# A change to a kernel

A Trainium2 kernel in raw Bass. Each change is traced through the code before it is run; then its result is given, and at the end why.

## The inputs

From the reference program:

~~~python
D_MODEL = 2048
BATCH = 1
SEQ = 256
DEPTH = 1
D_FF = 5632
CONV_WIDTH = 1024
CONV_K = 3
N_HEADS = 16
N_KV = 4
GROUP = N_HEADS // N_KV
HEAD_DIM = 64
ATTN_WIDTH = N_HEADS * HEAD_DIM
MIX_WIDTH = CONV_WIDTH + ATTN_WIDTH
KV_WIDTH = N_KV * HEAD_DIM
CMP_BLOCK = 32
CMP_STRIDE = 16
CMP_HIDDEN = 256
SLC_BLOCK = 64
SLC_TOPK = 16
N_LOCAL = 2
WINDOW = 512
Q_BLOCK = 128
N_GATES = 3
ROPE_THETA = 10000.0
EPS = 1e-6
NEG = -1e30
FORCE = 1e9
IN_WIDTH = 3 * CONV_WIDTH + ATTN_WIDTH + 6 * KV_WIDTH + N_GATES * N_HEADS
kernel_name = "hybrid_conv_nsa_macaron"
_drawn_inputs = setup_inputs
def setup_inputs(seed: int = 0) -> dict:
    key = jax.random.key(seed)
    ks = jax.random.split(key, 24)
    f32 = jnp.float32
    nrm = lambda k, shape, scale: (jax.random.normal(k, shape, f32) * scale)
    gain = lambda k, n: 1.0 + 0.02 * jax.random.normal(k, (DEPTH, n), f32)
    L = DEPTH
    return {
        "x": jax.random.normal(ks[0], (BATCH, SEQ, D_MODEL), f32),
        "ffn1_norm": gain(ks[1], D_MODEL),
        "ffn1_wg": nrm(ks[2], (L, D_MODEL, D_FF), D_MODEL ** -0.5),
        "ffn1_wu": nrm(ks[3], (L, D_MODEL, D_FF), D_MODEL ** -0.5),
        "ffn1_wd": nrm(ks[4], (L, D_FF, D_MODEL), D_FF ** -0.5),
        "mix_norm": gain(ks[5], D_MODEL),
        "w_in": nrm(ks[6], (L, D_MODEL, IN_WIDTH), D_MODEL ** -0.5),
        "conv_w": nrm(ks[7], (L, CONV_K, CONV_WIDTH), CONV_K ** -0.5),
        "cmp_k_w1": nrm(ks[8], (L, CMP_BLOCK, HEAD_DIM, CMP_HIDDEN), (CMP_BLOCK * HEAD_DIM) ** -0.5),
        "cmp_k_w2": nrm(ks[9], (L, CMP_HIDDEN, HEAD_DIM), CMP_HIDDEN ** -0.5),
        "cmp_k_pe": nrm(ks[10], (L, CMP_BLOCK, HEAD_DIM), 0.1),
        "cmp_v_w1": nrm(ks[11], (L, CMP_BLOCK, HEAD_DIM, CMP_HIDDEN), (CMP_BLOCK * HEAD_DIM) ** -0.5),
        "cmp_v_w2": nrm(ks[12], (L, CMP_HIDDEN, HEAD_DIM), CMP_HIDDEN ** -0.5),
        "cmp_v_pe": nrm(ks[13], (L, CMP_BLOCK, HEAD_DIM), 0.1),
        "conv_out_norm": gain(ks[14], CONV_WIDTH),
        "attn_out_norm": gain(ks[15], ATTN_WIDTH),
        "w_out": nrm(ks[16], (L, MIX_WIDTH, D_MODEL), MIX_WIDTH ** -0.5),
        "ffn2_norm": gain(ks[17], D_MODEL),
        "ffn2_wg": nrm(ks[18], (L, D_MODEL, D_FF), D_MODEL ** -0.5),
        "ffn2_wu": nrm(ks[19], (L, D_MODEL, D_FF), D_MODEL ** -0.5),
        "ffn2_wd": nrm(ks[20], (L, D_FF, D_MODEL), D_FF ** -0.5),
        "final_norm": 1.0 + 0.02 * jax.random.normal(ks[21], (D_MODEL,), f32),
    }
def setup_inputs(seed=0):
    import zlib
    import numpy as np
    out = dict(_drawn_inputs(seed))
    spreads = {}
    factors = {'ffn1_norm': 5.03,
     'cmp_k_pe': 5.458,
     'conv_out_norm': 5.827,
     'attn_out_norm': 5.85,
     'ffn2_norm': 8.0,
     'final_norm': 2.747}
    for name, (base, spread) in spreads.items():
        noise = np.random.default_rng([zlib.crc32(name.encode()), seed]).standard_normal(out[name].shape)
        drawn = base * np.exp(spread * noise) if base else spread * noise
        out[name] = __import__('jax').numpy.asarray(drawn.astype(out[name].dtype))
    for name, factor in factors.items():
        out[name] = (out[name] * factor).astype(out[name].dtype)
    return out
~~~

## The kernel

This version passes the check below. Parts that the changes do not touch are left out, as marked.

~~~python
import concourse.bass as bass
from concourse import mybir
from contextlib import ExitStack
F32 = mybir.dt.float32
F32R = mybir.dt.float32r
BF16 = mybir.dt.bfloat16
ALU = mybir.AluOpType
ACT = mybir.ActivationFunctionType
AX = mybir.AxisListType
P = 128
TOK = 256
NT = TOK // P
DM = 2048
FF = 5632
CH = 512
KD = DM // P
KF = FF // P
NFC = FF // CH
NDC = DM // CH
# ... lines 20 to 36 left out
PARTN = [6, 5]
# ... lines 38 to 146 left out
RS_FFN1, RS_MIX, RS_CONV, RS_ATT, RS_FFN2, RS_FINAL = range(6)
# ... lines 148 to 184 left out
def count(c, i=None, per=0):
    return c if i is None else i * per + c
def build_program(nc, a, out):
    USE, EXTRA, seen = mixer_banks()
    X_USE = {4: (0, NDC, seen[4]), 5: (0, NDC, seen[5])}
    def operand_use(which, b, n):
        return X_USE[4 + b][which] + n
    rows = lambda w: w.rearrange("(k p) n -> p k n", p=P)
    wg = [rows(a["ffn1_wg"][0]), rows(a["ffn2_wg"][0])]
    wu = [rows(a["ffn1_wu"][0]), rows(a["ffn2_wu"][0])]
    wd = [rows(a["ffn1_wd"][0]), rows(a["ffn2_wd"][0])]
    w_in = rows(a["w_in"][0])
    w_out = rows(a["w_out"][0])
    w1 = [a[f"cmp_{n}_w1"][0].rearrange("(k l) d f -> (l d) k f", l=2) for n in "kv"]
    w2 = [a[f"cmp_{n}_w2"][0].rearrange("(k p) d -> p k d", p=P) for n in "kv"]
    x_in = a["x"][0].rearrange("(t p) d -> p t d", p=P)
    y_out = out[0].rearrange("(t p) d -> p t d", p=P)
    x_parked = nc.dram_tensor("x_parked", (NT, P, DM), F32, kind="Internal").ap().rearrange("t p d -> p t d")
    at = [(nc.sbuf_base + 63) // 64 * 64]
    limit = nc.sbuf_usable_end
    def sb(name, shape, dt=F32):
        size = 2 if dt == BF16 else 4
        for n in shape[1:]:
            size *= n
        t = nc.alloc_sbuf_tensor_at(name, shape, dt, offset=at[0])
        at[0] += (size + 31) // 32 * 32
        assert at[0] <= limit, (name, at[0], limit)
        return t
    consts = sb("consts", [P, NCONST])
    vec_rows = sb("vec_rows", [P, P])
    vecs = sb("vecs", [P, NVEC])
    ident_b = sb("ident_b", [P, P], BF16)
    causal_b = sb("causal_b", [P, 2, P], BF16)
    cmask_b = sb("cmask_b", [P, NT, HEADS, NCP], BF16)
    w2k = sb("w2k", [P, 2, 2, HD])
    w2v = sb("w2v", [P, 2, HD])
    ssq = sb("ssq", [P, 6, NT, NDC])
    var = sb("var", [P, 6, NT])
    rs = sb("rs", [P, 6, NT])
    junk = sb("junk", [P, CH], BF16)
    x_at = at[0]
    x = sb("x", [P, NT, DM])
    raw = sb("raw", [P, SLOTS, GK, CH])
    w_hi = sb("w_hi", [P, SLOTS, GK, CH], F32R)
    w_lo = sb("w_lo", [P, SLOTS, GK, CH], F32R)
    h_at = at[0]
    hT_hi = sb("hT_hi", [P, KD, TOK], F32R)
    hT_lo = sb("hT_lo", [P, KD, TOK], F32R)
    zone = at[0]
    at[0] = h_at
    g_fin = sb("g_fin", [P, DM])
    at[0] = h_at + 4 * KD * TOK
    y_fin = sb("y_fin", [P, NT, DM])
    at[0] = zone
    guT_hi = sb("guT_hi", [P, 4 * PARTN[0], TOK], F32R)
    guT_lo = sb("guT_lo", [P, 4 * PARTN[0], TOK], F32R)
    wt_hi = sb("wt_hi", [P, 4, CH], F32R)
    wt_at = at[0]
    wt_lo = sb("wt_lo", [P, 4, CH], F32R)
    gs_hi = sb("gs_hi", [P, QUADS[0], 4, P], F32R)
    gs_at = at[0]
    gs_lo = sb("gs_lo", [P, QUADS[0], 4, P], F32R)
    hs_hi = sb("hs_hi", [P, 3, 4, P], F32R)
    hs_at = at[0]
    hs_lo = sb("hs_lo", [P, 3, 4, P], F32R)
    gu = sb("gu", [P, NT, CH])
    sq_at = at[0]
    gu_sq = sb("gu_sq", [P, NT, CH])
    gu_raw = sb("gu_raw", [P, NT, QB, CH // QB])
    at[0] = wt_at
    wt = sb("wt", [P, 4, CH])
    at[0] = gs_at
    gs = sb("gs", [P, QUADS[0], 4, P])
    at[0] = hs_at
    hs = sb("hs", [P, 3, 4, P])
    at[0] = sq_at
    z = sb("z", [P, 2, CH])
    at[0] = sq_at
    h_sum = sb("h_sum", [P, 3, CH])
    at[0] = zone
    p_cc = sb("p_cc", [P, NT, CH])
    p_q = sb("p_q", [P, NT, CONV])
    kv_at = at[0]
    p_kv = sb("p_kv", [P, NT, 2, KV, 2, HD])
    p_h = sb("p_h", [P, NT, CONV])
    p_b = sb("p_b", [P, NT, CONV])
    u_at = at[0]
    uT = sb("uT", [P, CT, TOK + 2])
    blk_at = at[0]
    pT_hi = sb("pT_hi", [P, GRP, CH], F32R)
    pT_lo = sb("pT_lo", [P, GRP, CH], F32R)
    k_at = at[0]
    k_hi = sb("k_hi", [P, KV, 2, TOK], F32R)
    k_lo = sb("k_lo", [P, KV, 2, TOK], F32R)
    prob_at = at[0]
    prob = sb("prob", [P, 2, GRP, CH])
    scr = sb("scr", [P, CONV])
    hid = scr[:, :].rearrange("p (a n) -> p a n", a=2)
    shifted = sb("shifted", [P, 2, P])
    pc = sb("pc", [P, NT, HEADS, NCP])
    den = sb("den", [P, NT, HEADS, 3])
    mins = sb("mins", [P, 2 * HEADS, 2])
    sums = sb("sums", [P, 2 * HEADS, 2])
    gate = sb("gate", [P, NT, HEADS, 3])
    cmin = sb("cmin", [P, NT, HEADS])
    csum = sb("csum", [P, NT, HEADS])
    top = at[0]
    yT = p_q[:, :, :].rearrange("p t (k m) -> p (t k) m", m=TOK)
    blk_f = p_b[:, :, :].rearrange("p t (k m) -> p (t k) m", m=P)
    kvd = p_h[:, :, :].rearrange("p t (v j d) -> p t v j d", v=2, j=KV)
    kT2 = uT[:, :, 0:TOK].rearrange("p (v j) t -> p v j t", v=2)
    at[0] = x_at
    q_st = sb("q_st", [P, HEADS // 2, 2, TOK], F32R)
    at[0] = kv_at
    v_st = sb("v_st", [P, NT, 2, KV, 2, HD], F32R)
    at[0] = blk_at
    p_kvc = sb("p_kvc", [P, NT, CH])
    at[0] = blk_at
    blk_st = sb("blk_st", [P, KD, 2, 2, KV * NCP], F32R)
    at[0] = blk_at
    aT_hi = sb("aT_hi", [P, CT, TOK], F32R)
    aT_lo = sb("aT_lo", [P, CT, TOK], F32R)
    at[0] = k_at
    ycT_hi = sb("ycT_hi", [P, CT, TOK], F32R)
    ycT_lo = sb("ycT_lo", [P, CT, TOK], F32R)
    at[0] = prob_at
    w_gate = sb("w_gate", [P, KD, NG])
    wg_st = sb("wg_st", [P, KD, 2, NG], F32R)
    gT = sb("gT", [P, TOK])
    at[0] = prob_at
    k_rot = sb("k_rot", [P, NT, 2, KV * HD])
    at[0] = prob_at + 8 * CONV
    qT = sb("qT", [P, 8, TOK])
    at[0] = prob_at
    att_sq = sb("att_sq", [P, CT, TOK])
    at[0] = u_at
    hidkT = sb("hidkT", [P, 2, KV * NCP])
    hidvT = sb("hidvT", [P, 2, KV, GRP, NCP])
    kcT = sb("kcT", [P, 2, 2, NCP])
    vcb = sb("vcb", [P, 2, GRP, HD])
    pcT = sb("pcT", [P, NT, 2, P])
    assert at[0] <= blk_at
    at[0] = top
# ... lines 328 to 336 left out
    with ctx:
# ... lines 338 to 371 left out
        gu_moved = sem("gu_moved")
# ... lines 373 to 379 left out
        hs_full = sem("hs_full")
# ... lines 381 to 605 left out
        def _(pe):
# ... lines 607 to 662 left out
            def job(c, n, hi, lo, pair, i=None, per=0, after={}, before={}, ends=True, start=0):
                for j in range(start, n):
# ... lines 665 to 667 left out
                    for f in after.get(j, ()):
# ... lines 669 to 714 left out
            def x_operand(which, j):
                pe.wait_ge(free[4 + j % 2], operand_use(which, j % 2, j // 2) + 1)
# ... lines 717 to 724 left out
            def ffn(f):
# ... lines 726 to 734 left out
                for p, (kind, q) in enumerate(FIRST):
                    if kind in (GATE, UP) and q not in ready:
                        x_operand(which, q)
# ... lines 738 to 782 left out
                def down(part):
# ... lines 784 to 787 left out
                    late = [g for g, (_, _, _, q) in enumerate(order) if q >= 2 * PARTN[part] - 2][0]
                    pe.wait_ge(silu_done, 2 * chunks_done)
                    pe.wait_ge(gu_lo, chunks_done - 1)
                    for g, (h, p, kind, q) in enumerate(order):
                        if g == late:
# ... lines 793 to 999 left out
            def mixer():
                after = {}
                def put(c, *fs):
                    after.setdefault(c, []).extend(fs)
# ... lines 1004 to 1029 left out
                for (job, j), c in AT.items():
                    n = job[-1]
                    if job[0] == "in":
# ... lines 1033 to 1038 left out
                        if n == 0:
                            x_operand(1, j)
# ... lines 1041 to 1062 left out
                    for f in after.get(c, ()):
# ... lines 1064 to 1071 left out
        def _(act):
# ... lines 1073 to 1080 left out
            def vectors():
# ... lines 1082 to 1096 left out
            def job(c, n, i=None, per=0, after={}, start=0):
                for j in range(start, n):
                    hi(c + j, i, per)
                    for f in after.get(j, ()):
# ... lines 1101 to 1109 left out
            def x_operand(which, n, b=None):
                vec0 = (V_FFN1, V_MIX, V_FFN2)[which]
                for b in range(2) if b is None else (b,):
                    scaled_operand(hT_hi, 4 * n + 2 * b, vec0, [(4 + b, operand_use(which, b, n))])
# ... lines 1114 to 1122 left out
            def root(phase):
                act.wait_ge(var_done, phase + 1)
                act.activation(var[:, phase, :], var[:, phase, :], ACT.Sqrt).then_inc(root_done, 1)
# ... lines 1126 to 1130 left out
                s = c % SLOTS
                act.wait_ge(landed[s], landed_value(c, i, CHUNK_SLOTS))
                act.wait_ge(group_done, count(c - SLOTS + 1, i, CHUNK_SLOTS))
                act.activation(w_hi[:, s, 1, :], raw[:, s, 1, :], ACT.Copy).then_inc(hi_ready, 1)
            def slot(f, c, kind, i=None):
                if kind == PAIR2:
                    hi_pair2(c, i)
                    wt_high(f, c - 1, 1, i)
                else:
                    hi(c, i, CHUNK_SLOTS)
                    if kind == PAIR:
                        wt_high(f, c, 0, i)
            def product1_copy(f, key, last, i=None):
                job = job_no(f, key)
                act.wait_ge(pair_done, count(pair_no(f, last) + 1, i, PAIRS))
                if job:
                    act.wait_ge(prod_used, count(job, i, 1))
                act.activation(z[:, 0, :], ps[:, PROD1, :], ACT.Copy).then_inc(prod1_copied, 1)
            def hs_high(f, late):
                sl = slice(0, 1) if late else slice(1, 3)
                act.wait_ge(hs_ready, 2 * f + late + 1)
                act.activation(hs_hi[:, sl, :, :], hs[:, sl, :, :], ACT.Copy).then_inc(hs_hi_ready, 1)
            def silu(f, n, i=None, tiles=range(NT)):
                if n == 0:
                    act.wait_ge(rs_done, (RS_FFN2 if f else RS_FFN1) + 1)
                else:
                    act.wait_ge(gu_squares, count(NFC * f + n, i, 1))
                for t in tiles:
                    act.wait_ge(gate_added, count(2 * (NFC * f + n) + t + 1, i, 2))
                    act.activation(gu[:, t, :], ps[:, t, :], ACT.Silu,
                                   scale=rs[:, RS_FFN2 if f else RS_FFN1, t:t + 1]).then_inc(silu_done, 1)
            def late_silu(f, n, t):
                if t == 0:
                    product1_copy(f, n, FFN0[f] + chunk_slot(n) + chunk_pairs(n)[-1])
                silu(f, n, tiles=(t,))
            def gu_operand(f, n, i=None):
                act.wait_ge(gu_moved, count(16 * QB * QB * (NFC * f + n + 1), i, 16 * QB * QB))
                part = int(n >= PART0[1])
                k = 4 * (n - PART0[part])
                dst = guT_hi[:, k:k + 4, :] if i is None else guT_hi[:, bass.ds(i * 4 + k, 4), :]
                act.activation(dst.rearrange("p k (g s) -> p k g s", s=SQ),
                               gu_raw[:, :, :, :].rearrange("p t a (k s) -> p k (t a) s", s=SQ),
                               ACT.Copy).then_inc(gu_hi, 1)
            def gs_high(n, quad, i=None):
                q = n - PART0[int(n >= PART0[1])]
                if quad is not None:
                    act.wait_ge(gs_ready, count(quad + 1, i, 1))
                    dst, src = [buf[:, q, :, :] if i is None else buf[:, bass.ds(i + q, 1), :, :].rearrange(
                        "p q s t -> p (q s) t") for buf in (gs_hi, gs)]
                    act.activation(dst, src, ACT.Copy).then_inc(gs_hi_ready, 1)
            def ffn(f):
                c = FFN0[f]
                phase = RS_FFN2 if f else RS_FFN1
                if f == 0:
                    def x_ready(n):
                        act.wait_ge(x_landed[n], 16)
                        if n == 0:
                            act.wait_ge(x_half_landed, 16)
                            act.wait_ge(warm_done, 2)
                    sq = [lambda n=n: square(RS_FFN1, n, lambda: x_ready(n)) for n in range(NDC)]
# ... lines 1191 to 1201 stand in the diff
                    for g in after.get(p, ()):
                        g()
                def chunk(n, i=None):
                    c = FFN0[f] + chunk_slot(n)
                    gu_at = 9 if n in THREE else 12
                    for p, (kind, _) in enumerate(chunk_table(n)):
# ... lines 1208 to 1213 stand in the diff
                            if p == gu_at:
                                gu_operand(f, n - 1, i)
                            if p == gu_at + 1:
                                gs_high(n - 1, quad_no(f, n - 1), i)
                        if n == PART0[1] and p == 0:
                            product1_copy(f, ("down", 0, 1), c - HALF[0] + last_pair(0, 1))
                        if p == 14 and n not in LATE:
                            product1_copy(f, n, c + chunk_pairs(n)[-1], i)
                        if p == 15 and n not in LATE:
                            silu(f, n, i, tiles=(0,))
                def down(part):
                    c = FFN0[f] + down_slot(part)
                    n_last = PART0[part] + PARTN[part] - 1
                    copies = {h * HALF[part] + left_end(part, h) + 2: h for h in range(NDC // 2)}
                    for g, (h, p, kind, _) in enumerate(down_job(part)):
                        slot(f, c + g, kind)
                        if n_last in LATE and g < NT:
                            late_silu(f, n_last, g)
                        if g == (12 if part == 0 else 10):
                            gu_operand(f, n_last)
                        if g in copies:
                            h1 = copies[g]
                            product1_copy(f, ("down", part, h1), c + h1 * HALF[part] + last_pair(part, h1))
                        if part == 1:
                            for n, g1 in enumerate((23, 25, 39)):
                                if g == g1 and (f or n < 2):
                                    x_square(RS_FINAL if f else RS_MIX, n, resid(R_FFN2B if f else R_FFN1B, n))
                            if f == 0 and g == X0_AT + 4:
                                x_operand(1, 0)
                for n in range(1, PARTN[0]):
                    chunk(n)
                down(0)
                for n in range(PART0[1], NFC):
                    chunk(n)
                down(1)
            def projected(jb):
                act.wait_ge(group_done, done("in", jb))
                if jb == 0:
                    act.wait_ge(rs_done, RS_MIX + 1)
                if jb == CB_UP:
                    act.wait_ge(blk_lo_ready, 2)
                if jb == CC_LO:
                    act.wait_ge(u_ready, 2)
                for t in range(NT):
                    src = ps[:, 2 * (jb % 2) + t, :]
                    if jb in (Q0, Q1):
                        dst = p_q[:, t, (jb - Q0) * CH:(jb - Q0) * CH + CH].rearrange("p (r two d) -> p two r d",
                                                                                       r=GRP, two=2)
                        src = src.rearrange("p (two r d) -> p two r d", r=GRP, two=2)
                    elif jb in (KS, KW):
                        dst = p_kv[:, t, jb - KS, :, :, :].rearrange("p j s d -> p s j d")
                        src = src.rearrange("p (s j d) -> p s j d", s=2, j=KV)
                    else:
                        buf, half = {KC: (p_kvc, 0), CC_UP: (p_cc, 0), CH_UP: (p_h, 1), CB_UP: (p_b, 1),
                                     CC_LO: (p_cc, 0), CB_LO: (p_b, 0)}[jb]
                        dst = buf[:, t, half * CH:half * CH + CH]
                    act.activation(dst, src, ACT.Copy, scale=rs[:, RS_MIX, t:t + 1]).then_inc(proj_done, 1)
            def q_operand(n):
                bank, u = USE["q", n]
                act.wait_ge(full[bank], u + 1)
# ... lines 1274 to 1413 left out
            def mixer():
                after = {}
                def put(c, *fs):
                    after.setdefault(c, []).extend(fs)
                put(MIX0, lambda: x_square(RS_MIX, NDC - 2, resid(R_FFN1B, NDC - 2)))
                put(MIX0 + 2, lambda: x_operand(1, 1))
                put(MIX0 + 4, lambda: x_operand(1, 2))
                put(MIX0 + 2, lambda: x_square(RS_MIX, NDC - 1, resid(R_FFN1B, NDC - 1)))
                put(MIX0 + 4, gate_w_load)
                put(MIX0 + 6, lambda: root(RS_MIX))
                put(MIX0 + 6, lambda: x_operand(1, NDC - 1))
# ... lines 1425 to 1468 left out
                put(o + 8, lambda: root(RS_CONV))
                put(o + 13, lambda: root(RS_ATT))
# ... lines 1471 to 1473 left out
                for n in range(NDC - 1):
                    put(AT[("out", NDC + n + 1), 3], lambda n=n: x_operand(2, n))
                    put(AT[("out", NDC + n + 1), 3] + 1, lambda n=n: x_square(RS_FFN2, n, resid(R_ATT, n)))
                return after
# ... lines 1478 to 1493 left out
            for t in range(NT):
                act.wait_ge(resid_done, resid(R_FFN2B, NDC - 1) - NT + t + 1)
                act.activation(junk[:, :], x[:, t, DM - CH:DM], ACT.Square,
# ... lines 1497 to 1500 left out
                act.activation(v, v, ACT.Sqrt, scale=1.0 / DM,
# ... lines 1502 to 1510 left out
        def _(dve):
# ... lines 1512 to 1532 left out
            def job(c, n, i=None, per=0, after={}, start=0):
                for j in range(start, n):
                    lo(c + j, i, per)
                    for f in after.get(j, ()):
                        f()
            OP_X = {0: 0, 1: 2 * NDC, 2: 2 * (2 * NDC)}
            def scaled_operand(hi_t, lo_t, tile0, vec0, banks, op0):
                for b, bank in enumerate(banks):
                    dve.wait_ge(operand_hi, op0 + b + 1)
                    for kk in range(2):
                        k = tile0 + 2 * b + kk
                        ins = stt(out=lo_t[:, k, :], in0=ps[:, bank, kk * TOK:kk * TOK + TOK],
                                  scalar=vecs[:, vec0 + k:vec0 + k + 1], in1=hi_t[:, k, :].bitcast(F32),
                                  op0=ALU.mult, op1=ALU.subtract)
                    ins.then_inc(free[bank], 1)
            def x_operand(which, n, b=None):
                vec0 = (V_FFN1, V_MIX, V_FFN2)[which]
                for b in range(2) if b is None else (b,):
                    scaled_operand(hT_hi, hT_lo, 4 * n + 2 * b, vec0, (4 + b,), OP_X[which] + 2 * n + b)
            def variance(phase, width, ssq_count, cols=NDC):
                dve.wait_ge(ssq_done, ssq_count)
                if cols > 1:
                    seq(nc.vector.tensor_reduce(var[:, phase, :], ssq[:, phase, :, 0:cols], axis=AX.X, op=ALU.add))
                    src = var[:, phase, :]
                else:
                    src = ssq[:, phase, :, 0]
                nc.vector.tensor_scalar(var[:, phase, :], src, 1.0 / width, EPS, ALU.mult,
                                        ALU.add).then_inc(var_done, 1)
            def inverse_root(phase):
                dve.wait_ge(root_done, phase + 1)
                nc.vector.reciprocal(rs[:, phase, :], var[:, phase, :]).then_inc(rs_done, 1)
                dve.wait_ge(rs_done, phase + 1)
            def weight_sums(f, c, i=None):
                s, no = c % SLOTS, pair_no(f, c)
                for u in range(2):
                    dve.wait_ge(landed[s + u], landed_value(c + u, i, CHUNK_SLOTS))
                if no:
                    dve.wait_ge(pair_done, count(no, i, PAIRS))
                w = raw[:, s:s + 2, :, :].rearrange("p u k n -> p (u k) n")
                tt(wt[:, T1:T3 + 1, :], w[:, 2, :].unsqueeze(1).to_broadcast([P, 2, CH]), w[:, 0::3, :],
                   ALU.subtract).then_inc(t1_ready, 1)
                dve.wait_ge(t1_ready, count(no + 1, i, PAIRS))
                tt(wt[:, T2, :], w[:, 3, :], wt[:, T1, :], ALU.subtract).then_inc(t2_ready, 1)
                dve.wait_ge(t2_ready, count(no + 1, i, PAIRS))
                tt(wt[:, T4, :], w[:, 1, :], wt[:, T2, :], ALU.subtract).then_inc(t_ready, 1)
            def wt_low(f, c, half, i=None):
                dve.wait_ge(t_hi_ready, count(2 * pair_no(f, c) + half + 1, i, 2 * PAIRS))
                sl = slice(2 * half, 2 * half + 2)
                tt(wt_lo[:, sl, :], wt[:, sl, :], wt_hi[:, sl, :].bitcast(F32),
                   ALU.subtract).then_inc(t_lo_ready, 1)
            def slot(f, c, kind, i=None):
                if kind == PAIR2:
                    s = c % SLOTS
                    dve.wait_ge(hi_ready, count(c + 1, i, CHUNK_SLOTS))
                    tt(w_lo[:, s, 1, :], raw[:, s, 1, :], w_hi[:, s, 1, :].bitcast(F32),
                       ALU.subtract).then_inc(lo_ready, 1)
                    wt_low(f, c - 1, 1, i)
                else:
                    lo(c, i, CHUNK_SLOTS)
                    if kind == PAIR:
                        weight_sums(f, c, i)
                        wt_low(f, c, 0, i)
            def h_sums(f, late, step):
                sl = slice(0, 1) if late else slice(1, 3)
                no, k0, quads = 2 * f + late + 1, 2 if late else 4, 1 if late else 2
                h = h_sum[:, sl, :].rearrange("p q (r t) -> p q r t", r=2)
                block_ = lambda t, kk: h[:, :, kk, t * P:t * P + P]
                o = lambda n: hs[:, sl, n - 1, :]
                if step == 0:
                    for b in range(2):
                        dve.wait_ge(free[4 + b], operand_use(2 if f else 0, b, 1) + 1)
                    pick = lambda buf: buf[:, k0:k0 + 2 * quads, :].rearrange("p (q r) t -> p q r t", q=quads)
                    tt(h, pick(hT_hi).bitcast(F32), pick(hT_lo).bitcast(F32), ALU.add).then_inc(hs_full, 1)
                    dve.wait_ge(hs_full, no)
                    tt(o(1), block_(1, 0), block_(1, 1), ALU.add).then_inc(hs1_ready, 1)
                    tt(o(3), block_(1, 0), block_(0, 0), ALU.subtract)
                else:
                    dve.wait_ge(hs1_ready, no)
                    tt(o(2), o(1), block_(0, 0), ALU.subtract).then_inc(hs2_ready, 1)
                    dve.wait_ge(hs2_ready, no)
                    tt(o(4), block_(0, 1), o(2), ALU.subtract).then_inc(hs_ready, 1)
            def hs_low(f, late):
                sl = slice(0, 1) if late else slice(1, 3)
                dve.wait_ge(hs_hi_ready, 2 * f + late + 1)
                tt(hs_lo[:, sl, :, :], hs[:, sl, :, :], hs_hi[:, sl, :, :].bitcast(F32),
                   ALU.subtract).then_inc(hs_lo_ready, 1)
            def product_sums(f, key, i=None):
                no = count(job_no(f, key) + 1, i, 1)
                tt(z[:, 0, :], ps[:, PROD6, :], z[:, 0, :], ALU.add).then_inc(prod_d, 1)
                dve.wait_ge(prod_d, no)
                tt(z[:, 1, :], ps[:, PROD7, :], z[:, 0, :], ALU.add).then_inc(prod_e, 1)
                dve.wait_ge(prod_e, no)
            def right_sums(f, key, i=None):
                no = count(job_no(f, key) + 1, i, 1)
                tt(z[:, 0, :], ps[:, PROD5, :], z[:, 0, :], ALU.add).then_inc(prod_f, 1)
                dve.wait_ge(prod_f, no)
                tt(z[:, 1, :], ps[:, PROD7, :], z[:, 0, :], ALU.add).then_inc(prod_free, 1)
            def gate_products(f, n, i=None):
                dve.wait_ge(prod1_copied, count(job_no(f, n) + 1, i, 1))
                tt(ps[:, 0, :], ps[:, 0, :], z[:, 0, :], ALU.add).then_inc(gate_added, 1)
                product_sums(f, n, i)
                tt(ps[:, 1, :], ps[:, 1, :], z[:, 1, :], ALU.add).then_inc(gate_added, 1)
            def up_products(f, n, i=None):
                dve.wait_ge(group_done, count(FFN0[f] + chunk_slot(n) + CHUNK_SLOTS, i, CHUNK_SLOTS))
                dve.wait_ge(prod_free, count(job_no(f, n) + 1, i, 1))
                tt(ps[:, 2:4, :], ps[:, 2:4, :], z[:, :, :], ALU.add).then_inc(prod_used, 1)
                dve.wait_ge(prod_used, count(job_no(f, n) + 1, i, 1))
            def left_residual(f, part, h, step):
                key = ("down", part, h)
                job = job_no(f, key)
                n, done = 2 * h, 2 * (2 * (2 * f + part) + h)
                cols = slice(n * CH, n * CH + CH)
                def add(t):
                    stt(out=x[:, t, cols], in0=z[:, t, :], scalar=0.5, in1=x[:, t, cols], op0=ALU.mult,
                        op1=ALU.add).then_inc(left_added, 1)
                    dve.wait_ge(left_added, done + t + 1)
                if step == 0:
                    dve.wait_ge(group_done, FFN0[f] + down_slot(part, h) + left_end(part, h))
                    dve.wait_ge(prod1_copied, job + 1)
                    for t in range(NT):
                        stt(out=x[:, t, cols], in0=ps[:, t, :], scalar=0.5, in1=x[:, t, cols], op0=ALU.mult,
                            op1=ALU.add).then_inc(left_read, 1)
                elif step == 1:
                    dve.wait_ge(left_read, done + 2)
                    add(0)
                    tt(z[:, 0, :], ps[:, PROD6, :], z[:, 0, :], ALU.add).then_inc(prod_d, 1)
                elif step == 2:
                    dve.wait_ge(prod_d, job + 1)
# ... lines 1661 to 1681 left out
                dve.wait_ge(right_read, NT * (2 * f + h + 1))
            def up(f, n, i=None):
                dve.wait_ge(silu_done, count(2 * (NFC * f + n + 1), i, 2))
                for t in range(NT):
                    stt(out=gu[:, t, :], in0=ps[:, 2 + t, :], scalar=rs[:, RS_FFN2 if f else RS_FFN1, t:t + 1],
                        in1=gu[:, t, :], op0=ALU.mult, op1=ALU.mult).then_inc(gu_done, 1)
            def gs_parts(n, i):
                q = n - PART0[int(n >= PART0[1])]
                return [b[:, q, :, :] if i is None else b[:, bass.ds(i + q, 1), :, :].rearrange(
                    "p q s t -> p (q s) t") for b in (gs_lo, gs, gs_hi)]
            def gu_sums(f, n, quad, i=None):
                if quad is not None:
                    dve.wait_ge(gu_moved, count(16 * QB * QB * (NFC * f + n + 1), i, 16 * QB * QB))
                    _, buf, _ = gs_parts(n, i)
                    o = lambda m: buf[:, m - 1, :].rearrange("p (a s) -> p a s", s=SQ)
                    src = lambda t, kk: gu_raw[:, t, :, (2 + kk) * SQ:(3 + kk) * SQ]
                    tt(o(1), src(1, 0), src(1, 1), ALU.add).then_inc(gs1_ready, 1)
                    tt(o(3), src(1, 0), src(0, 0), ALU.subtract)
                    dve.wait_ge(gs1_ready, count(quad + 1, i, 1))
                    tt(o(2), o(1), src(0, 0), ALU.subtract).then_inc(gs2_ready, 1)
                    dve.wait_ge(gs2_ready, count(quad + 1, i, 1))
                    tt(o(4), src(0, 1), o(2), ALU.subtract).then_inc(gs_ready, 1)
            def gu_operand(f, n, quad, i=None):
                dve.wait_ge(gu_hi, count(NFC * f + n + 1, i, 1))
                k = 4 * (n - PART0[int(n >= PART0[1])])
                sl = slice(k, k + 4) if i is None else bass.ds(i * 4 + k, 4)
                split = lambda u: u.rearrange("p k (g s) -> p k g s", s=SQ)
                ins = tt(split(guT_lo[:, sl, :]), gu_raw[:, :, :, :].rearrange("p t a (k s) -> p k (t a) s", s=SQ),
                         split(guT_hi[:, sl, :].bitcast(F32)), ALU.subtract)
                if quad is None:
                    ins.then_inc(gu_lo, 1)
            def gs_low(n, quad, i=None):
                if quad is not None:
                    dve.wait_ge(gs_hi_ready, count(quad + 1, i, 1))
                    low, buf, high = gs_parts(n, i)
                    tt(low, buf, high.bitcast(F32), ALU.subtract).then_inc(gu_lo, 1)
            def gu_transpose(f, n, i=None):
                dve.wait_ge(gu_done, count(2 * (NFC * f + n + 1), i, 2))
                for t in range(NT):
                    ins = nc.vector.transpose(gu_sq[:, t, :].rearrange("p (c k s) -> p c k s", c=QB, s=SQ),
                                              gu[:, t, :].rearrange("p (k c s) -> p c k s", c=QB, s=SQ))
                ins.then_inc(gu_squares, 1)
            def residual(n, done, pair, scale):
                dve.wait_ge(group_done, done)
                for t in range(NT):
                    xs = x[:, t, n * CH:n * CH + CH]
                    stt(out=xs, in0=ps[:, 2 * pair + t, :], scalar=scale(t), in1=xs,
                        op0=ALU.mult, op1=ALU.add).then_inc(resid_done, 1)
            half = lambda t: 0.5
            def final_gains(n):
                dve.wait_ge(g_fin_landed, 16)
                dve.wait_ge(resid_done, resid(R_FFN2B, n))
                for t in range(NT):
                    cols = slice(n * CH, n * CH + CH)
                    tt(y_fin[:, t, cols], x[:, t, cols], g_fin[:, cols], ALU.mult).then_inc(xg_ready, 1)
            def ffn(f):
                c = FFN0[f]
                if f == 0:
                    first_operands()
# ... lines 1741 to 1754 stand in the diff
                    slot(f, c + p, kind)
                    for g in after.get(p, ()):
                        g()
                def chunk(n, i=None):
                    c = FFN0[f] + chunk_slot(n)
                    gu_at = 9 if n in THREE else 12
                    for p, (kind, _) in enumerate(chunk_table(n)):
                        slot(f, c + p, kind, i)
                        if n == PART0[1]:
                            if p in TURN_STEPS:
                                left_residual(f, 0, 1, TURN_STEPS.index(p))
# ... lines 1766 to 1772 stand in the diff
                            if n - 1 in LATE and p == 1:
                                right_sums(f, n - 1)
                            if p == 2:
                                up_products(f, n - 1, i)
                                up(f, n - 1, i)
                            if p == 3:
                                gu_transpose(f, n - 1, i)
                            if p == gu_at:
                                gu_sums(f, n - 1, quad_no(f, n - 1), i)
                            if p == gu_at + 1:
                                gu_operand(f, n - 1, quad_no(f, n - 1), i)
                            if p == (14 if n in THREE else gu_at + 1):
                                gs_low(n - 1, quad_no(f, n - 1), i)
                        if p == 14 and n not in LATE:
                            gate_products(f, n, i)
                        if p == 15 and n not in LATE:
                            right_sums(f, n, i)
                def down(part):
                    c = FFN0[f] + down_slot(part)
                    n_last = PART0[part] + PARTN[part] - 1
                    order = down_job(part)
                    steps_at = left_steps(part)
                    for g, (h, p, kind, _) in enumerate(order):
                        slot(f, c + g, kind)
                        if n_last in LATE and g == 0:
                            gate_products(f, n_last)
                        if n_last in LATE and g == 1:
                            right_sums(f, n_last)
                        if g == 2:
                            up_products(f, n_last)
                            up(f, n_last)
                        if g == 3:
                            gu_transpose(f, n_last)
                        if g == (12 if part == 0 else 10):
                            gu_operand(f, n_last, None)
                        if g in steps_at:
                            for step in steps_at[g]:
                                left_residual(f, part, *step)
                        if part == 0 and g == HALF[0] + 4:
                            right_residual(f, 0)
                        if part == 1:
                            if g == HALF[1] + 2:
                                residual(1, FFN0[f] + down_slot(1, 1), 1, half)
                            if f == 0 and g == X0_AT + 4:
                                x_operand(1, 0)
                            if f == 1 and g in (23, 25, 39):
                                final_gains((23, 25, 39).index(g))
                for n in range(1, PARTN[0]):
                    chunk(n)
                down(0)
                for n in range(PART0[1], NFC):
                    chunk(n)
                down(1)
            def rope(x_lo, x_hi, x_all, s_lo, s_hi, s_all, cos, sin, shape_half, shape_all, last_out=None,
                     last_in=None):
                seq(tt(s_lo, x_hi, sin[0].to_broadcast(shape_half), ALU.mult))
                seq(tt(s_hi, x_lo, sin[1].to_broadcast(shape_half), ALU.mult))
                seq(tt(x_all, x_all, cos.to_broadcast(shape_all), ALU.mult))
                if last_out is None:
# ... lines 1832 to 2084 left out
            def mixer():
                after = {}
                def put(c, *fs):
                    after.setdefault(c, []).extend(fs)
                put(MIX0 + 2, lambda: x_operand(1, 1))
                put(MIX0 + 4, lambda: x_operand(1, 2))
                put(MIX0 + 1, lambda: residual(NDC - 1, MIX0, 1, half))
                put(MIX0 + 4, lambda: variance(RS_MIX, DM, 2 * NDC))
                put(MIX0 + 6, lambda: x_operand(1, NDC - 1))
                put(MIX0 + 7, lambda: inverse_root(RS_MIX))
# ... lines 2095 to 2138 left out
                put(o + 8, conv_variance, lambda: inverse_root(RS_CONV))
# ... lines 2140 to 2144 left out
                put(o + 13, att_variance, lambda: inverse_root(RS_ATT))
# ... lines 2146 to 2153 left out
                for n in range(NDC - 1):
                    put(AT[("out", NDC + n + 1), 3], lambda n=n: x_operand(2, n))
                return after
# ... lines 2157 to 2170 left out
            nc.vector.tensor_scalar(v, v, 1.0 / DM, EPS, ALU.mult, ALU.add).then_inc(final_var, 1)
            for t in range(NT):
# ... lines 2173 to 2176 left out
                xs = x[:, t, DM - CH:DM]
# ... lines 2178 to 2180 left out
                tt(y_fin[:, t, DM - CH:DM], xs, g_fin[:, DM - CH:DM], ALU.mult).then_inc(xg_ready, 1)
# ... lines 2182 to 2213 left out
def kernel(**inputs):
# ... lines 2215 to 2224 left out
    out = nc.dram_tensor("out_0_dram", (1, TOK, DM), _mybir.dt.from_np(_np.dtype("float32")),
# ... lines 2226 to 2229 left out
~~~

## The check

Each version is built for the chip and then run in the instruction-level simulator with its race detector on. The run must end, and the outputs must be finite and agree with the reference within bounds. A version can fail by a data race, a semaphore race, a deadlock, NaN or inf, wrong values, a read of memory that it has not written, or a refusal by the build. The simulator fills memory that was never written with NaN and refuses most reads of bytes that still belong to an earlier tile. The race detector takes semaphore waits and drains, with what follows from them, as order. Queue order serves between TensorE's matmuls and transposes, except in the row-tile case below; on another engine it does not order a compute instruction's write after an earlier compute instruction's read, whatever the distance. It also counts as data races, when nothing orders them, two engines on one PSUM bank and 32-partition quadrant, reads included; two matmuls from different row tiles of one tiling mode into one bank and quadrant; and two Pool instructions in which different Q7 cores both read or both write the same 16 partitions, the cores being counted from each operand's start partition. A wait on an engine's compute instruction covers its earlier compute instructions. Most reads of SBUF or PSUM bytes last written under another tensor's name are refused, padding included.

## Change 1, to the kernel above

~~~diff
--- before.py
+++ after.py
@@ -1191,11 +1191,11 @@
                     op = [lambda n=n: x_operand(0, n) for n in range(NDC)]
                     first_operands()
                     x_operand(0, 0, 1)
-                    after = {1: [sq[0]], 2: [op[1]], 3: [sq[1]], 4: [op[2]],
-                             5: [lambda: hs_high(0, 0), sq[2]], 6: [op[3], sq[3]], 7: [lambda: root(RS_FFN1)], 10: [vectors], 15: [lambda: hs_high(0, 1)]}
+                    after = {2: [op[1]], 4: [op[2]], 6: [lambda: hs_high(0, 0), op[3]], 7: [sq[0]],
+                             10: [vectors, sq[1]], 11: [sq[2]], 14: [sq[3]], 15: [lambda: root(RS_FFN1)]}
                 else:
                     after = {2: [lambda: x_square(RS_FFN2, NDC - 1, resid(R_ATT, NDC - 1))], 3: [lambda: hs_high(1, 0)],
-                             5: [lambda: x_operand(2, NDC - 1)], 6: [lambda: root(RS_FFN2)], 15: [lambda: hs_high(1, 1)]}
+                             5: [lambda: x_operand(2, NDC - 1)], 6: [lambda: root(RS_FFN2)]}
                 for p, (kind, _) in enumerate(FIRST):
                     if f or p:
                         slot(f, c + p, kind)
@@ -1208,6 +1208,8 @@
                         slot(f, c + p, kind, i)
                         if n - 1 in LATE and n != PART0[1] and p < NT:
                             late_silu(f, n - 1, p)
+                        if n == 1 and p == 8:
+                            hs_high(f, 1)
                         if n - 1 not in LATE and p == 0:
                             silu(f, n - 1, i, tiles=(1,))
                         if n != PART0[1]:
@@ -1741,14 +1743,13 @@
                     x_operand(0, 0, 1)
                     op = [lambda n=n: x_operand(0, n) for n in range(NDC)]
                     after = {2: [op[1]], 3: [lambda: h_sums(0, 0, 0)], 4: [op[2]], 5: [lambda: h_sums(0, 0, 1)],
-                             6: [op[3], lambda: hs_low(0, 0), lambda: variance(RS_FFN1, DM, NDC)],
-                             7: [lambda: inverse_root(RS_FFN1)]}
+                             6: [lambda: hs_low(0, 0)], 7: [op[3]], 14: [lambda: variance(RS_FFN1, DM, NDC)],
+                             15: [lambda: inverse_root(RS_FFN1)]}
                 else:
                     after = {1: [lambda: residual(NDC - 1, FFN0[1], 1, att_scale)],
                              2: [lambda: h_sums(1, 0, 0), lambda: h_sums(1, 0, 1)], 3: [lambda: hs_low(1, 0)],
                              4: [lambda: variance(RS_FFN2, DM, 3 * NDC)],
                              5: [lambda: x_operand(2, NDC - 1)], 7: [lambda: inverse_root(RS_FFN2)]}
-                after[14] = [lambda: h_sums(f, 1, 0), lambda: h_sums(f, 1, 1)]
                 for p, (kind, _) in enumerate(FIRST):
                     if f == 0 and p == 0:
                         continue
@@ -1766,7 +1767,9 @@
                             if p == 3:
                                 right_residual(f, 1)
                         else:
-                            if n == 1 and p == 4:
+                            if n == 1 and p in (7, 8):
+                                h_sums(f, 1, p - 7)
+                            if n == 1 and p == 9:
                                 hs_low(f, 1)
                             if n - 1 in LATE and p == 0:
                                 gate_products(f, n - 1)
~~~

### Trace

1. Hunks in order.
   - ACT `ffn(0)` first chunk: the squares move from steps 1, 3, 5, 6 to 7, 10, 11, 14; `hs_high(0, 0)` goes from 5 to 6; `root(RS_FFN1)` from 7 to 15; `hs_high(0, 1)` leaves. Touches `ssq`, `junk`, `var`, `hs_hi`, `hT_hi`.
   - ACT `ffn(1)` first chunk: `hs_high(1, 1)` leaves step 15.
   - ACT `chunk`: `hs_high(f, 1)` is added at chunk 1, p == 8.
   - DVE `ffn(0)` first chunk: `op[3]` moves from 6 to 7, `variance` from 6 to 14, `inverse_root` from 7 to 15.
   - DVE both ffns: `after[14]`, with both late `h_sums` steps, is removed.
   - DVE `chunk`: late `h_sums` steps 0 and 1 at chunk 1, p == 7 and 8; `hs_low(f, 1)` moves from p == 4 to p == 9. Touches `h_sum`, `hs`, `hs_lo`.

2. Do the moved squares and root form a cycle? ACT runs `sq[0]` to `sq[3]` at 7, 10, 11, 14. DVE runs `variance(RS_FFN1, DM, NDC)` after slot 14 and waits on `ssq_done` for the four; the last is issued by ACT at 14, which needs nothing from DVE's later steps in the printed lines. ACT then does slot 15 and `root`, which waits `var_done` ≥ 1, raised by DVE at 14. DVE's slot 15 needs ACT's slot 15, which precedes `root`. `inverse_root` after slot 15 waits `root_done` ≥ 1. The chain goes forward only.

3. Does a reader of `rs` come before `inverse_root`? `silu(0, 0, ...)` waits `rs_done` ≥ `RS_FFN1 + 1`, and on ACT the call for n = 0 is made from chunk 1 (through `late_silu` or p == 0). DVE's `up(f, 0)` at chunk 1 p == 2 follows `silu_done`. Both are later than step 15.

4. Is the early half, `hs_high(0, 0)`, still fed? DVE makes `h_sums(0, 0, 1)` after slot 5, and `hs_ready` becomes 1. ACT at 6 waits `hs_ready` ≥ 1, and DVE at 6 runs `hs_low(0, 0)` after `hs_hi_ready` ≥ 1. ACT does slot 6 before that wait, so DVE's slot 6 can pass. Then `op[3]` runs on ACT at 6 and on DVE at 7; DVE waits `operand_hi`, already on its way. The PE lines that use the fourth operand are left out; no cycle shows in the printed ones.

5. The late half, waits in order. DVE chunk 1, p = 7: `h_sums(f, 1, 0)` waits `free[4]`, `free[5]` at `operand_use(..., b, 1) + 1`, the second x operand, long complete. It adds and raises `hs_full` to `no` = 2f + 2; the early call raised 2f + 1, so the count agrees. p = 8: `hs1_ready` ≥ 2f + 2, then `hs2_ready`, then `hs_ready` to 2f + 2. ACT at p = 8, after its slot, waits `hs_ready` ≥ 2f + 2. DVE p = 9: `hs_low` waits `hs_hi_ready` ≥ 2f + 2. DVE's slot 8 needs only ACT's slot 8, so the two engines do not block one another. When PE first takes the late quad is in lines left out.

6. Whose bytes does `h_sum` hold at p = 7? With `at[0] = sq_at`, `gu_sq` was placed first: NT × CH × 4 = 4096 bytes from `sq_at`; `gu_raw` follows at `sq_at` + 4096. `z` (4096 bytes) and `h_sum` (3 × 2048 = 6144 bytes) both start at `sq_at` again. The late call takes `sl = slice(0, 1)`, thus bytes 0 to 2047: `z[:, 0, :]`, and also the whole of `gu_sq[:, 0, :]`.

7. Against `z`: last use for chunk 0 is `up_products(f, 0)` at chunk 1, p == 2, whose add raises `prod_used`; the DVE then waits `prod_used` for that same job. So the `z` read is done before p = 7. The next `z` writer is `product1_copy` on ACT at p == 14 (or in a late place), after ACT's `hs_high` wait on `hs_ready`. DVE's last read of `h_sum`, in `o(4)`, is the instruction that raises it. Closed on both sides.

8. Against `gu_sq`: chunk 1, p == 3 runs `gu_transpose(f, 0)`. n = 1 differs from PART0[1] = 6, so the `else` branch holds. It writes `gu_sq[:, t, :]` for t = 0, 1 and raises `gu_squares`. The names and the counts then show a move of `gu_sq` to `gu_raw`: no printed compute instruction reads `gu_sq` or writes `gu_raw`, while `gu_moved` is awaited at `16 * QB * QB * (NFC * f + n + 1)`, that is QB × QB DMAs of 16 each. So DMAs read `gu_sq` after `gu_squares`, and their end is known only from the full `gu_moved`. The Trainium skill's DMA page (DMA: Bandwidth & Descriptors) says the completion semaphore at its full increment is the ordering a kernel author has.

9. Is a wait on `gu_moved` met by DVE before p = 7 of chunk 1? DVE's waits on it are in `gu_sums`, called at `gu_at`, 9 or 12, and `gu_operand` comes one step later through `gu_hi`. Both come after p = 7. Might ACT carry it through `hi_ready`? ACT's wait is in `gu_operand(f, n - 1, i)` at p == gu_at, so its slots 4 to 7 are issued before it. `silu` waits `gu_squares`, which only says that the transpose is finished. PE's `gu_lo` wait printed is in `down`. `landed[s]` counts weight loads, not these copies. The issuing code of the DMA engines is left out, so a transitive order from there is not visible.

10. How did the old place escape? There the late `h_sums` ran at step 14 of the first chunk, before any `gu_transpose` of that ffn, and `hs_low` at chunk 1 p == 4 touches only `hs`, `hs_hi`, `hs_lo`. `product1_copy` at p == 14 follows ACT's own `gu_moved` wait at 9 or 12. The other users of `sq_at` in this stretch are thus on the safe side of the move; the new position, p = 7, is between the transpose at 3 and the wait at 9 or 12.

11. What does the run see? The DVE write `h_sum[:, 0]` follows DMA reads of `gu_sq[:, 0, :]` with nothing printed ordering them. Four slots pass between, so the copy has probably ended in time and the numbers may well be right; the detector looks at order, not luck. Were the copy late, it would read `h_sum` bytes under the name `gu_sq`, a read that the simulator refuses unless the race is reported first; that needs a slow schedule.

12. Ranking. The unordered DMA read of `gu_sq` and DVE write of `h_sum` is met at chunk 1, p = 7 of the first ffn, on every schedule. A refusal over names, or a stall over the late quad in PE lines left out, is only possible. The forecast is a data race in SBUF.

Verdict before the run: it fails with a data race (chance of passing: 9 in 100).

### Result

The version failed with a data race.

~~~text
RaceCondition: Single-core race (core 0)
WRITE(h_sum_84) without proper synchronization with prior op READ(gu_sq_78) that updates gu_moved to 16, but this WRITE only waited on gu_moved >= 0. The prior op is SDMA packets on SWDGE queue 0 (qPoolDynamic) engines 0,1,2,3,4,5,6,7,8,9,10,11,12,13,14,15 (#11 on engine 0).
Prior Instruction I-1604 :  PL DMACopy out=[dt.float32@gu_raw_79_set:[[1024, 32], [512, 2], [1, 128]]] in=[dt.float32@gu_sq_78_set:[[1024, 32], [512, 2], [1, 128]]] queue=qPoolDynamic mode=Copy oob_is_err=True cce_op=AluOpType.bypass single_packet=False ant_dge_precooked=False  update:S[gu_moved]+=16
Current Instruction I-14387 : DVE TensorTensor wait:S[bank_free5]>=2 out=[dt.float32@h_sum_84_set:[[1536, 128], [1, 512]]] in=[dt.float32@hT_hi_65_set+512:[[4096, 128], [1, 512]], dt.float32@hT_lo_66_set+512:[[4096, 128], [1, 512]]] op=AluOpType.add  update:S[hs_full]++1
~~~

## Trying a fix

Steps 8 and 9 found this fault. The DVE `TensorTensor` raising `hs_full` writes `h_sum` over `gu_sq`, which the Pool-queued DMA still reads. Its counted `gu_moved` is 0; the late call needs all `QB * QB` copies' increments of chunk 0, for either `f`.

~~~diff
--- before.py
+++ after.py
@@ -1602,4 +1602,6 @@
                 o = lambda n: hs[:, sl, n - 1, :]
                 if step == 0:
+                    if late:
+                        dve.wait_ge(gu_moved, 16 * QB * QB * (NFC * f + 1))
                     for b in range(2):
                         dve.wait_ge(free[4 + b], operand_use(2 if f else 0, b, 1) + 1)
~~~

The full count for chunk 0 orders every copy out of `gu_sq` before `h_sum` is written, and `gu_squares` was already raised at p == 3. The main risk is a deadlock: if the left-out Pool code issues those copies only after work beyond p == 7, the earlier wait would stall. A late-quad fault on PE could also have been hidden. The copies likely depend on the transpose alone, so passing is favoured. Chance of passing: 79 in 100.

The patched version passed the check.

The pass confirms that the added wait orders the late sum of both `f` after all the copies, and that neither it nor the late quad stalls in simulation; the patched version was not run on a chip. The forecast's guess at left-out Pool code, that the copies likely depend on the transpose alone, is only shown not to deadlock. The patch cures the fault and keeps the whole change; the vector engine now waits for those copies at p == 7, where its first printed wait that covered them stood at `gu_at` or one step after it.

## Why change 1 failed

The deciding rule is that a compute engine's write must be ordered after a DMA's read of the same bytes, and the DMA's full completion count, waited for by that engine or by one that it has since waited on, gives that order; the Trainium skill (DMA: Bandwidth & Descriptors) states the latter. Before the change, the late sum stood in `after[14]` of the first chunk, ahead of that ffn's first transpose. On a chip a late DMA would copy hidden-state sums into `gu_raw`; how often is not run.

The trace in hindsight. The forecast before the run was right. Step 6 found the shared bytes, and steps 8 and 9 set the p = 7 write between the transpose and the first `gu_moved` wait; they decided it and hold.

Steps 8 and 9 inferred the DMA from `gu_moved` counts because its issuing code is left out; the message confirms it. Step 8's `PART0[1]` = 6 was likewise inferred from `PARTN`. Steps 4, 5 and 12 left open a stall on the tensor engine: the patched version keeps the changed step positions and passed, so no such stall shows in simulation. The name refusal of step 11 was not what was reported.

To carry over. When a write to an overlaid buffer is moved in a schedule, list every tenant of those bytes and check that the write is ordered against each one's accesses at the new place. Where a compute engine's write must come after a DMA's access, a wait for the DMA's full completion count before the write, on the writing engine or on an engine that it has since waited on, gives that order.
